# A change to a kernel

A Trainium2 kernel in Tile. Each change is traced through the code before it is run; then its result is given, and at the end why.

## The inputs

From the reference program:

~~~python
D_MODEL = 1024
BATCH = 1
SEQ = 512
DEPTH = 1
GM_GROUPS = 4
GM_DIM = 128
GM_WIDTH = GM_GROUPS * GM_DIM
GM_CHUNK = 128
GDN_HEADS = 4
GDN_DK = 128
GDN_DV = 128
GDN_QK_WIDTH = GDN_HEADS * GDN_DK
GDN_V_WIDTH = GDN_HEADS * GDN_DV
GDN_CONV = 4
GDN_CHUNK = 64
D_MIX = GM_WIDTH + GDN_V_WIDTH
IN_SPLITS = (GM_WIDTH, 2 * GM_WIDTH, 2 * GM_WIDTH + GDN_QK_WIDTH, 2 * GM_WIDTH + 2 * GDN_QK_WIDTH, 2 * GM_WIDTH + 2 * GDN_QK_WIDTH + GDN_V_WIDTH, 2 * GM_WIDTH + 2 * GDN_QK_WIDTH + 2 * GDN_V_WIDTH, 2 * GM_WIDTH + 2 * GDN_QK_WIDTH + 2 * GDN_V_WIDTH + GDN_HEADS)
IN_COLS = IN_SPLITS[-1] + GDN_HEADS
N_EXPERTS = 32
TOP_K = 4
D_FF = D_MODEL
SWIGLU_LIMIT = 7.0
SWIGLU_ALPHA = 1.702
MOE_BLOCK = 256
N_MOD = 6
EPS = 1e-6
kernel_name = 'hybrid_gmlp_gdn_moe_adaln'
_drawn_inputs = setup_inputs
def setup_inputs(seed: int = 0) -> dict:
    key = jax.random.key(seed)
    ks = jax.random.split(key, 24)
    L, D = DEPTH, D_MODEL
    def nrm(k, shape, s):
        return s * jax.random.normal(k, shape, jnp.float32)
    return {
        'x': nrm(ks[0], (BATCH, SEQ, D), 1.0),
        'c': nrm(ks[1], (BATCH, D), 1.0),
        'w_ada': nrm(ks[2], (L, D, N_MOD * D), 0.5 * D ** -0.5),
        'b_ada': nrm(ks[3], (L, N_MOD * D), 0.02),
        'norm1_w': 1.0 + nrm(ks[4], (L, D), 0.05),
        'w_in': nrm(ks[5], (L, D, IN_COLS), D ** -0.5),
        'gm_vnorm_w': 1.0 + nrm(ks[6], (L, GM_GROUPS, GM_DIM), 0.05),
        'gm_w_spatial': nrm(ks[7], (L, GM_GROUPS, GM_CHUNK, GM_CHUNK), GM_CHUNK ** -0.5),
        'gm_b_spatial': 1.0 + nrm(ks[8], (L, GM_GROUPS, GM_CHUNK), 0.1),
        'gdn_conv_w': nrm(ks[9], (L, GDN_CONV, 2 * GDN_QK_WIDTH + GDN_V_WIDTH), GDN_CONV ** -0.5),
        'gdn_a_log': jnp.log(jax.random.uniform(ks[10], (L, GDN_HEADS), jnp.float32, 1.0, 16.0)),
        'gdn_dt_bias': jnp.log(jnp.expm1(jax.random.uniform(ks[11], (L, GDN_HEADS), jnp.float32, 1e-3, 1e-1))),
        'gdn_onorm_w': 1.0 + nrm(ks[12], (L, GDN_DV), 0.05),
        'w_out': nrm(ks[13], (L, D_MIX, D), D_MIX ** -0.5),
        'norm2_w': 1.0 + nrm(ks[14], (L, D), 0.05),
        'w_router': nrm(ks[15], (L, D, N_EXPERTS), D ** -0.5),
        'b_router': nrm(ks[16], (L, N_EXPERTS), 0.01),
        'w_gu': nrm(ks[17], (L, N_EXPERTS, D, 2 * D_FF), D ** -0.5),
        'b_gu': nrm(ks[18], (L, N_EXPERTS, 2 * D_FF), 0.02),
        'w_down': nrm(ks[19], (L, N_EXPERTS, D_FF, D), D_FF ** -0.5),
        'b_down': nrm(ks[20], (L, N_EXPERTS, D), 0.02),
        'norm_f_w': 1.0 + nrm(ks[21], (D,), 0.05),
    }
def setup_inputs(seed=0):
    import zlib
    import numpy as np
    out = dict(_drawn_inputs(seed))
    spreads = {}
    factors = {'norm1_w': 2.702,
     'gm_vnorm_w': 6.891,
     'gm_b_spatial': 2.859,
     'gdn_dt_bias': 3.218,
     'gdn_onorm_w': 5.553,
     'b_router': 36.959,
     'b_gu': 47.136,
     'b_down': 56.497,
     'norm2_w': 6.921}
    for name, (base, spread) in spreads.items():
        noise = np.random.default_rng([zlib.crc32(name.encode()), seed]).standard_normal(out[name].shape)
        drawn = base * np.exp(spread * noise) if base else spread * noise
        out[name] = jnp.asarray(drawn.astype(out[name].dtype))
    for name, factor in factors.items():
        out[name] = (out[name] * factor).astype(out[name].dtype)
    return out
~~~

## The kernel

This version passes the check below. Parts that the changes do not touch are left out, as marked.

~~~python
from contextlib import ExitStack
import concourse.bass as bass
import concourse.tile as tile
from concourse import mybir
F32 = mybir.dt.float32
F32R = mybir.dt.float32r
BF16 = mybir.dt.bfloat16
I32 = mybir.dt.int32
U32 = mybir.dt.uint32
AF = mybir.ActivationFunctionType
OP = mybir.AluOpType
AX = mybir.AxisListType
PSUM = bass.MemoryType.PSUM
DRAM = bass.MemoryType.DRAM
P = 128
SEQ = 512
D = 1024
KC = D // P
NT = SEQ // P
NE = 32
TOPK = 4
EPS = 1e-6
NEG = -1e30
COL_U, COL_GV, COL_Q, COL_K, COL_V, COL_Z, COL_AB = 0, 512, 1024, 1536, 2048, 2560, 3072
N_CHUNK = 8
CH = 64
# ... lines 27 to 32 stand in the diff
def row_bcast(src, offset, n, parts=P):
    return bass.AP(tensor=src.tensor, offset=src.offset + offset, ap=[[0, parts], [1, n]])
def hybrid_block(tc, x, c, w_ada, b_ada, norm1_w, w_in, gm_vnorm_w, gm_w_spatial, gm_b_spatial,
                 gdn_conv_w, gdn_a_log, gdn_dt_bias, gdn_onorm_w, w_out, norm2_w, w_router,
                 b_router, w_gu, b_gu, w_down, b_down, norm_f_w, out, dbg=None, n_exp=NE):
    nc = tc.nc
    V, S, G, T = nc.vector, nc.scalar, nc.gpsimd, nc.tensor
    top = ExitStack()
    const = top.enter_context(tc.tile_pool(name="const", bufs=1, side="left"))
    r0 = top.enter_context(tc.tile_pool(name="r0", bufs=1, side="left"))
    ry = ExitStack()
    yp = ry.enter_context(tc.tile_pool(name="yp", bufs=1, side="right"))
    pps = ExitStack()
    psB = pps.enter_context(tc.tile_pool(name="psB", bufs=8, space=PSUM))
# ... lines 47 to 49 left out
    def mm(o, l, r, start=True, stop=True):
        T.matmul(o, l, r, start=start, stop=stop, skip_group_check=True)
    def bank(shape=None):
        return psB.tile(shape or [P, 512], F32, name="bank", tag="bank")
    def rsqrt(dst, src, pool):
        shp = [P, src.free_size()]
        a = pool.tile(shp, F32, name=f"rs{shp[1]}", bufs=2)
        y = pool.tile(shp, F32, name=f"ry{shp[1]}", bufs=2)
        V.tensor_scalar(a.bitcast(I32), src.bitcast(I32), 1, None, op0=OP.logical_shift_right)
        V.tensor_scalar(y.bitcast(I32), a.bitcast(I32), -1.0, 1597463007.0, op0=OP.mult, op1=OP.add)
        for i in range(3):
            V.scalar_tensor_tensor(a, y, -0.5, y, op0=OP.mult, op1=OP.mult)
            V.tensor_tensor(a, a, src, op=OP.mult)
            V.scalar_tensor_tensor(dst if i == 2 else y, a, 1.5, y, op0=OP.add, op1=OP.mult)
    pro = ExitStack()
    pp = pro.enter_context(tc.tile_pool(name="pro", bufs=1, side="right", reuse_waits="tile"))
    pre = ExitStack()
    pq = pre.enter_context(tc.tile_pool(name="pre", bufs=1, side="right"))
# ... lines 68 to 79 left out
    def load_ada1(half):
        for k in range(KC):
            w = pq.tile([P, 2, 512], F32, name="ada1", bufs=12)
            nc.sync.dma_start(w, w_ada[0, k * P:(k + 1) * P, 0:2048].rearrange(
                "p (s h c) -> p s h c", s=2, h=2)[:, :, half, :])
            ada1[half, k] = w
    load_ada1(0)
    jp = pp.tile([P, P], I32, name="jp")
    G.iota(jp, pattern=[[1, P]], base=0, channel_multiplier=-1)
    ident = const.tile([P, P], F32, name="ident")
    V.tensor_scalar(ident, jp, 0.0, None, op0=OP.is_equal)
    ones = pp.tile([P, P], F32, name="ones")
    V.memset(ones, 1.0)
    one_col = ones[:, 0:1]
    cols_ps = bank([P, 125])
    T.transpose(cols_ps, vt, ident[0:125, 0:125])
    cols = const.tile([P, 125], F32, name="cols")
    V.tensor_copy(cols, cols_ps)
    c_act = const.tile([P, KC], F32, name="c_act")
    S.activation(c_act, cols[:, 0:8], AF.Silu)
    n1c, n2c, onc, bac = cols[:, 8:16], cols[:, 16:24], cols[:, 72:73], cols[:, 73:121]
    def convc(j, blk):
# ... lines 102 to 114 stand in the diff
    def w_cols(c0):
        return w_in[0, :, c0:c0 + 256]
# ... lines 117 to 124 stand in the diff
    n_used = [0]
    def ahead(n):
        while len(ready) < min(n_used[0] + n, len(order)):
            src, i = order[len(ready)]
            f = len(ready) - n_in
            g1f = (f // 2) % 2
            ready.append(load_half(src, i, g1row[:, None, g1f * 512:(g1f + 1) * 512].to_broadcast([P, 2, 512])
                                   if f >= 0 else None))
    def take():
        ahead(3)
        n_used[0] += 1
        return ready[n_used[0] - 1]
    def proj_half(ps, w, i, j):
        hi, lo = w
        js = slice(j * P, (j + 1) * P)
        n = 0
        for a, b in ((hi, hhi), (lo, hhi), (hi, hlo)):
            for k in range(4):
                mm(ps, a[:, k, js], b[:, i * 4 + k, :], start=i == 0 and n == 0, stop=i == 1 and n == 11)
                n += 1
    hT = r0.tile([P, KC, SEQ], F32, name="hT", tag="f16")
# ... lines 146 to 148 left out
        S.activation(sq, xts[t], AF.Square, accum_out=ss[:, t:t + 1])
    V.tensor_scalar(ss, ss, 1.0 / D, EPS, op0=OP.mult, op1=OP.add)
    rsqrt(ss, ss, pq)
    for t in range(NT):
        V.tensor_scalar(xts[t], xts[t], ss[:, t:t + 1], None, op0=OP.mult)
    for kk in range(2):
        for t in range(NT):
            ps = bank([P, 4, P])
            for j in range(4):
                k = kk * 4 + j
                T.transpose(ps[:, j, :], xts[t][:, k * P:(k + 1) * P], ident)
            S.activation(hT[:, kk * 4:kk * 4 + 4, t * P:(t + 1) * P], ps, AF.Copy)
    sel2 = const.tile([P, 2], F32, name="sel2")
    V.tensor_tensor(sel2[:, 0:1], ident[:, 0:1], ident[:, 32:33], op=OP.add)
    V.tensor_tensor(sel2[:, 1:2], ident[:, 64:65], ident[:, 96:97], op=OP.add)
    g1row = pp.tile([P, D], F32, name="g1row")
# ... lines 165 to 167 left out
    hhi = yp.tile([P, KC, SEQ], F32R, name="hhi", tag="hi16")
    hlo = yp.tile([P, KC, SEQ], F32R, name="hlo", tag="lo16")
    def modulate(half):
        mrow = bank()
        for k in range(KC):
            for s_ in range(2):
                g = s_ * 2 + k % 2
                mm(mrow[g * 32:g * 32 + 32, :], c_act[:, k:k + 1].to_broadcast([P, 32]),
                   ada1[half, k][:, s_, :], start=k < 2, stop=k >= KC - 2)
        mrs = pq.tile([P, 512], F32, name="mrs")
        V.tensor_copy(mrs, mrow)
        mc = bank([P, 4, 2])
        for j in range(4):
            mm(mc[:, j, :], mrs[:, j * P:(j + 1) * P], sel2)
        ks = slice(half * 4, half * 4 + 4)
        V.tensor_tensor(sh1[:, ks], mc[:, :, 0], bac[:, half * 4:half * 4 + 4], op=OP.add)
        V.tensor_tensor(s1[:, ks], mc[:, :, 1], bac[:, 8 + half * 4:12 + half * 4], op=OP.add)
        V.scalar_tensor_tensor(s1[:, ks], s1[:, ks], 1.0, n1c[:, ks], op0=OP.add, op1=OP.mult)
        for k in range(half * 4, half * 4 + 4):
            V.tensor_scalar(hT[:, k, :], hT[:, k, :], s1[:, k:k + 1], sh1[:, k:k + 1],
                            op0=OP.mult, op1=OP.add)
            S.activation(hhi[:, k, :], hT[:, k, :], AF.Copy)
            V.tensor_tensor(hlo[:, k, :], hT[:, k, :], hhi[:, k, :].bitcast(F32), op=OP.subtract)
# ... lines 191 to 193 left out
    fps = [bank() for _ in range(6)]
    for f in range(3):
        w = take()
# ... lines 197 to 201 left out
    pre.close()
    gds = ExitStack()
    gd = gds.enter_context(tc.tile_pool(name="gd", bufs=1, side="right", reuse_waits="tile"))
    ivs = ExitStack()
    iv = ivs.enter_context(tc.tile_pool(name="iv", bufs=1, side="right", reuse_waits="tile"))
    jp64 = gd.tile([P, CH], I32, name="jp64")
    V.tensor_copy(jp64[0:64, :], jp[0:64, 0:64])
    V.tensor_copy(jp64[64:128, :], jp[64:128, 64:128])
    tri64 = gd.tile([P, CH], F32, name="tri64")
    V.tensor_scalar(tri64, jp64, 0.0, None, op0=OP.is_ge)
    strict64 = gd.tile([P, CH], F32, name="strict64")
    V.tensor_scalar(strict64, jp64, 0.0, None, op0=OP.is_gt)
    id64 = gd.tile([P, CH], F32, name="id64")
    V.tensor_scalar(id64, jp64, 0.0, None, op0=OP.is_equal)
    mneg = gd.tile([P, CH], BF16, name="mneg")
    V.tensor_scalar(mneg, jp64, 0.0, NEG, op0=OP.is_lt, op1=OP.mult)
    ident_b = gd.tile([P, P], BF16, name="ident_b")
    V.tensor_copy(ident_b, ident)
# ... lines 220 to 224 left out
    V.scalar_tensor_tensor(tribd, jp, 0.0, bd1, op0=OP.is_ge, op1=OP.mult)
    ii = gd.tile([P, 32], I32, name="ii")
    G.iota(ii, pattern=[[1, 32]], base=0, channel_multiplier=0)
    pi = gd.tile([P, 32], I32, name="pi")
    G.iota(pi, pattern=[[0, 32]], base=0, channel_multiplier=1)
    id32 = gd.tile([P, 32], F32, name="id32")
    lvl = gd.tile([P, 5, 32], F32, name="lvl")
# ... lines 232 to 243 left out
    V.tensor_scalar(lvl, lvl, 0.0, None, op0=OP.max)
# ... lines 245 to 250 left out
        t = gd.tile([P, SEQ], F32, name="cv", tag="cv", bufs=3)
        S.activation(t, ps, AF.Copy, scale=convc(3, blk))
# ... lines 253 to 257 left out
    def bc_col(a, n):
        return a[:, :, None].to_broadcast([P, a.shape[1], n])
# ... lines 260 to 280 left out
        G.iota(si, pattern=[[1, 2], [4, 2], [2, 2]], base=0, channel_multiplier=0)
        sp = gd.tile([16, 8], I32, name="sp")
        G.iota(sp, pattern=[[0, 8]], base=0, channel_multiplier=1)
        V.tensor_scalar(sp, sp, 7, None, op0=OP.bitwise_and)
# ... lines 285 to 295 left out
        for ch in range(N_CHUNK):
# ... lines 297 to 306 left out
        V.tensor_scalar(tmp(2), tmp(1), 2.0, None, op0=OP.add)
        V.reciprocal(tmp(3), tmp(2))
        V.tensor_tensor(tmp(4), tmp(1), tmp(3), op=OP.mult)
        V.tensor_tensor(tmp(5), tmp(4), tmp(4), op=OP.mult)
# ... lines 311 to 313 left out
        V.scalar_tensor_tensor(tmp(6), tmp(6), 1.0, tmp(4), op0=OP.add, op1=OP.mult)
        V.tensor_scalar(ga, ga, 0.0, None, op0=OP.max)
        V.scalar_tensor_tensor(ga, tmp(6), 2.0, ga, op0=OP.mult, op1=OP.add)
# ... lines 317 to 320 left out
        S.activation(tmp(7), beta, AF.Exp, scale=-1.0)
        V.tensor_scalar(tmp(7), tmp(7), 1.0, None, op0=OP.add)
# ... lines 323 to 341 left out
    V.tensor_scalar(trif, jp, 0.0, None, op0=OP.is_ge)
    bsp = gd.tile([P, 4, P], F32, name="bsp")
# ... lines 344 to 349 left out
    def ada_rest():
        free = [0, 1, 2, 3]
        steps = [(part, k) for part in range(2, 6) for k in range(KC)]
# ... lines 353 to 359 left out
        for part in range(2, 6):
# ... lines 361 to 400 left out
            if part == 2:
                for half in range(2):
                    fs = slice(half * 512, (half + 1) * 512)
                    ps = bank()
                    mm(ps, ones, acc[:, fs])
                    V.tensor_tensor(g1row[:, fs], g1row[:, fs], ps, op=OP.add)
            elif part == 5:
                for half in range(2):
                    fs = slice(half * 512, (half + 1) * 512)
                    ps = bank()
                    mm(ps, ones, acc[:, fs])
                    V.tensor_tensor(g2f[:, fs], g2f[:, fs], ps, op=OP.add)
            else:
                ps = bank([P, KC])
                for i in range(KC):
                    mm(ps[:, i:i + 1], acc[:, i * P:(i + 1) * P], one_col)
                dst = sh2 if part == 3 else s2
                V.tensor_tensor(dst, ps, bac[:, part * 8:part * 8 + 8], op=OP.add)
                if part == 4:
                    V.scalar_tensor_tensor(s2, s2, 1.0, n2c, op0=OP.add, op1=OP.mult)
            free.append(ab_)
            yield
    background = ada_rest()
    def rep(m, n):
        return m[:, None, :].to_broadcast([P, n, m.shape[1]])
    kT = gd.tile([P, N_CHUNK, 2, 2, CH], F32, name="kT", tag="kz")
    qT = gd.tile([P, N_CHUNK, 2, 2, CH], F32, name="qT")
    vT = gd.tile([P, N_CHUNK, 2, 2, CH], F32, name="vT", tag="vo")
    def proj(use):
        ps = [bank() for _ in range(2)]
        for i in range(2):
            w = take()
            for j in range(2):
                proj_half(ps[j], w, i, j)
                if i:
                    late.append(lambda j=j: use(j, ps[j]))
                yield
    def conv_to(dst, hp, base):
        return lambda hb, ps: conv_silu(ps, base + hp * 2 + hb, dst[:, :, hp, hb, :])
    def first_fill():
        yield from proj(conv_to(qT, 1, 0))
        for hp in range(2):
            yield from proj(conv_to(vT, hp, 8))
    fill_from = [first_fill()]
    late = []
    n_back = 2
    def fill(n):
        for i in range(n):
            if fill_from:
                done = late[:]
                late.clear()
                if next(fill_from[0], fill_from) is fill_from:
                    fill_from.pop(0)
                for f in done:
                    f()
            for _ in range(n_back):
                next(background, None)
# ... lines 458 to 461 left out
    for f in range(3):
        w = take()
        for hb in range(2):
            proj_half(fps[f * 2 + hb], w, 1, hb)
            for g in late:
                g()
            late.clear()
            use = conv_to(*((kT, f, 4) if f < 2 else (qT, 0, 0)))
            late.append(lambda use=use, hb=hb, ps=fps[f * 2 + hb]: use(hb, ps))
# ... lines 471 to 474 left out
    fill(1)
    pw = bank([P, 4, P])
    for g in range(4):
        T.transpose(pw[:, g, :], wsl[:, g, :], ident)
    V.tensor_tensor(wsT, pw, rep(trif, 4), op=OP.mult)
    NC2 = N_CHUNK * 2
    gcf, egf = gcol.rearrange("p c h -> p (c h)"), eg.rearrange("p c h -> p (c h)")
    bef = beta.rearrange("p c h -> p (c h)")
    gt = iv.tile([P, NC2, CH], F32, name="gt", tag="gt")
    dec = gd.tile([P, NC2, CH], F32, name="dec")
    decs = iv.tile([P, NC2, CH], F32, name="decs", tag="xf")
    V.tensor_tensor(gt, bc_col(gaf, CH), rep(tri64, NC2), op=OP.mult)
    for g in range(2):
        gs = slice(g * 8, g * 8 + 8)
        gr = bank([P, 8, CH])
        mm(gr, ident_b, rep(mneg, 8), start=True, stop=False)
        mm(gr, bd1, gt[:, gs, :], start=False, stop=True)
        V.tensor_tensor(dec[:, gs, :], gr, bc_col(gcf[:, gs], CH), op=OP.subtract)
        S.activation(dec[:, gs, :], dec[:, gs, :], AF.Exp)
        G.tensor_tensor(decs[:, gs, :], dec[:, gs, :], rep(strict64, 8), op=OP.mult)
    ssk = gd.tile([P, 2, NC2], F32, name="ssk")
    nrm = gd.tile([P, 7, NC2], F32, name="nrm")
    rk, rq, rki, b2, brk, kd, bkd = (nrm[:, i, :] for i in range(7))
    mt = iv.tile([P, NC2, CH], F32, name="mt", tag="mt")
    scr = iv.tile([P, NC2, CH], F32, name="scr", tag="gt")
    for g in range(2):
        gs = slice(g * 8, g * 8 + 8)
        kk = bank([P, 8, CH])
        for c8 in range(8):
            ch, hp = divmod(g * 8 + c8, 2)
            for hb in range(2):
                mm(kk[hb * 64:hb * 64 + 64, c8, :], kT[:, ch, hp, hb, :], kT[:, ch, hp, hb, :])
        V.tensor_tensor(scr[:, gs, :], kk, rep(id64, 8), op=OP.mult)
        V.tensor_tensor(mt[:, gs, :], kk, decs[:, gs, :], op=OP.mult)
    V.tensor_reduce(ssk[:, 0, :], scr, axis=AX.X, op=OP.add)
    V.tensor_scalar(ssk[:, 0, :], ssk[:, 0, :], EPS, None, op0=OP.add)
    fill(1)
    rsqrt(rk, ssk[:, 0, :], gd)
    V.tensor_tensor(brk, bef, rk, op=OP.mult)
    V.tensor_tensor(b2, brk, rk, op=OP.mult)
    V.tensor_tensor(mt, mt, bc_col(b2, CH), op=OP.mult)
    V.tensor_tensor(rki, ssk[:, 0, :], rk, op=OP.mult)
    V.tensor_tensor(kd, edf, rk, op=OP.mult)
    V.tensor_tensor(bkd, brk, kd, op=OP.mult)
    fill(1)
    md = iv.tile([P, NC2, 32], F32, name="md")
# ... lines 521 to 533 stand in the diff
    for gs in halves:
        turn(gs)
    fill(1)
    for n in range(4):
        p1s = []
        for gs in halves:
            p1 = bank([P, 8, 32])
            p1s.append(p1)
# ... lines 542 to 548 stand in the diff
        p2s = []
        for gs in halves:
            p2 = bank([P, 8, 32])
            p2s.append(p2)
            for c8 in range(8):
                for q in range(4):
                    r = slice(q * 32, q * 32 + 32)
                    mm(p2[r, c8, :], w1[r, gs.start + c8, :], xtd[r, gs.start + c8, :])
        for gs, p2 in zip(halves, p2s):
            V.tensor_tensor(xtd[:, gs, :], xtd[:, gs, :], p2, op=OP.subtract)
            turn(gs)
        fill(1)
    q_lo = [slice(hb * 64, hb * 64 + 32) for hb in range(2)]
    q_hi = [slice(hb * 64 + 32, hb * 64 + 64) for hb in range(2)]
    p1 = bank([P, NC2, 32])
    for cc in range(NC2):
        for a, b in zip(q_lo, q_hi):
            mm(p1[b, cc, :], mt[a, cc, 32:64], xd[a, cc, :])
    for b in q_hi:
        S.activation(w1[b], p1[b], AF.Copy)
    fill(1)
    p2 = bank([P, NC2, 32])
    for cc in range(NC2):
        for a, b in zip(q_lo, q_hi):
            mm(p2[a, cc, :], w1[b, cc, :], xtd[b, cc, :])
    xf = iv.tile([P, NC2, CH], F32, name="xf", tag="xf")
    for b in q_hi:
        V.memset(xf[b, :, 0:32], 0.0)
    for a, b in zip(q_lo, q_hi):
        G.tensor_copy(xf[a, :, 0:32], xtd[a])
        G.tensor_copy(xf[b, :, 32:64], xtd[b])
        V.tensor_scalar(xf[a, :, 32:64], p2[a], -1.0, None, op0=OP.mult)
    xfe = iv.tile([P, NC2, CH], F32, name="xfe", tag="gt")
    xfv = gd.tile([P, NC2, CH], F32, name="xfv")
    V.tensor_tensor(xfe, xf, bc_col(egf, CH), op=OP.mult)
    V.tensor_tensor(xfv, xf, bc_col(rki, CH), op=OP.mult)
    while fill_from:
        fill(1)
    qkt = gd.tile([P, NC2, CH], F32, name="qkt")
    scr = iv.tile([P, NC2, CH], F32, name="scr2", tag="mt")
    for g in range(4):
        gs = slice(g * 4, g * 4 + 4)
        kk = bank([P, 4, 2, CH])
        for c4 in range(4):
            ch, hp = divmod(g * 4 + c4, 2)
            for hb in range(2):
                r = slice(hb * 64, hb * 64 + 64)
                mm(kk[r, c4, 0], qT[:, ch, hp, hb, :], qT[:, ch, hp, hb, :])
                mm(kk[r, c4, 1], kT[:, ch, hp, hb, :], qT[:, ch, hp, hb, :])
        V.tensor_tensor(scr[:, gs, :], kk[:, :, 0, :], rep(id64, 4), op=OP.mult)
        V.tensor_tensor(qkt[:, gs, :], kk[:, :, 1, :], dec[:, gs, :], op=OP.mult)
    V.tensor_reduce(ssk[:, 1, :], scr, axis=AX.X, op=OP.add)
    V.tensor_scalar(ssk[:, 1, :], ssk[:, 1, :], EPS, None, op0=OP.add)
    rsqrt(rq, ssk[:, 1, :], gd)
    G.tensor_tensor(qkt, qkt, bc_col(rk, CH), op=OP.mult)
    ktk = gd.tile([P, NC2, P], F32, name="ktk")
    vtk = gd.tile([P, NC2, P], F32, name="vtk")
    for src, dst in ((kT, ktk), (vT, vtk)):
        for g in range(4):
            pk = bank([P, 4, P])
            for c4 in range(4):
                ch, hp = divmod(g * 4 + c4, 2)
                T.transpose(pk[:, c4, :], src[:, ch, hp].rearrange("p b i -> p (b i)"), ident)
            S.activation(dst[:, g * 4:g * 4 + 4, :], pk, AF.Copy)
    nz = gd.tile([P, 2, NC2, CH], F32, name="nz", tag="kz")
    for g in range(2):
        for hb in range(2):
            r = slice(hb * 64, hb * 64 + 64)
            pz = bank([P, 8, CH])
            for c8 in range(8):
                mm(pz[:, c8, :], ktk[r, g * 8 + c8, :], xfe[r, g * 8 + c8, :])
            S.activation(nz[:, hb, g * 8:g * 8 + 8, :], pz, AF.Copy, scale=-1.0)
    ivs.close()
    xp = top.enter_context(tc.tile_pool(name="xp", bufs=1, side="left", reuse_waits="tile"))
# ... lines 623 to 627 left out
    V.tensor_copy(sel_i, ident[0:96, 0:96])
# ... lines 629 to 631 left out
    def bias_parts():
        for q in range(6):
            src = b_down[0, :, (q - 4) * 512:(q - 3) * 512] if q > 3 else b_gu[0, :, q * 512:(q + 1) * 512]
            bf = gd.tile([96, 512], F32, name="bf", tag="cv", bufs=3)
# ... lines 636 to 638 left out
            yield
            V.tensor_copy(bo, bf)
            V.tensor_tensor(bf[0:64], bf[0:64], bo[0:64], op=OP.subtract)
            V.tensor_copy(bo[0:64], bf[0:64])
            yield
            V.tensor_tensor(bf[0:32], bf[0:32], bo[0:32], op=OP.subtract)
            V.tensor_copy(bo[0:32], bf[0:32])
            yield
    for _ in background:
        pass
    yy = r0.tile([P, KC, SEQ], F32, name="yy", tag="f16")
    ya, yb = yy[:, 0:4], yy[:, 4:8]
    yhi = yp.tile([P, KC, SEQ], F32R, name="yhi", tag="hi16")
    ylo = yp.tile([P, KC, SEQ], F32R, name="ylo", tag="lo16")
# ... lines 653 to 660 stand in the diff
        pgs = [bank([P, 2, 256]) for _ in range(2)]
        for i in range(2):
            hi, lo = take()
            for t in range(NT):
                n = 0
                for a, b in ((hhi, hi), (hhi, lo), (hlo, hi)):
                    for k in range(4):
                        mm(pgs[t // 2][:, t % 2, :], a[:, i * 4 + k, t * P:(t + 1) * P], b[:, k, :],
                           start=i == 0 and n == 0 and t % 2 == 0, stop=i == 1 and n == 11)
                        n += 1
                if t % 2:
                    yield
        def norm():
            for tp in range(2):
                gv = gd.tile([P, 2, 2, P], F32, name="gv", bufs=2)
                S.activation(gv.rearrange("p t a b -> p t (a b)"), pgs[tp], AF.Gelu)
                gsq = gd.tile([P, 4, P], F32, name="gsq")
                gss = gd.tile([P, 4], F32, name="gss", bufs=2)
                gvf = gv.rearrange("p t a b -> p (t a) b")
                V.tensor_tensor(gsq, gvf, gvf, op=OP.mult)
                V.tensor_reduce(gss, gsq, axis=AX.X, op=OP.add)
                V.tensor_scalar(gss, gss, 1.0 / P, EPS, op0=OP.mult, op1=OP.add)
                rsqrt(gss, gss, gd)
                V.tensor_tensor(gvf, gvf, bc_col(gss, P), op=OP.mult)
                then.append((half, tp * 2 * P, gv))
        late.append(norm)
    def gate_mix(half, t0, gv):
        pz = bank([P, 2, 2, P])
# ... lines 689 to 701 stand in the diff
        n = 0
        for i, (hi, lo) in enumerate(w):
            for a, b in ((yhi, hi), (ylo, hi), (yhi, lo)):
                for k in range(2):
                    mm(ps, a[:, part * 4 + i * 2 + k, ts], b[:, k, :], start=n == 0, stop=n == 11)
                    n += 1
# ... lines 708 to 732 stand in the diff
                late.append(out_mm(0, w, f, t))
                yield
    fill_from.append(second_fill())
    background = bias_parts()
    n_back = 1
    st = gd.tile([P, 2, 2, P], F32, name="st")
    oo = gd.tile([P, NC2, P], F32, name="oo", tag="vo")
# ... lines 740 to 745 stand in the diff
        po = bank([P, 2, 2, P])
        vk = gd.tile([P, 2, P], F32, name="vk", bufs=2)
        vn = gd.tile([P, 2, P], F32, name="vn", bufs=2)
        for hb, hp in pairs:
            mm(pv[rows[hb], hp, :], xfv[rows[hb], ch * 2 + hp, :], vtk[rows[hb], ch * 2 + hp, :],
               start=hp == 0, stop=ch == 0)
        if ch:
            for hb, hp in pairs:
                mm(pv[rows[hb], hp, :], nz[:, hb, ch * 2 + hp, :], st[:, hb, hp, :], start=False, stop=True)
        V.tensor_tensor(vk, pv, bc_col(bkd[:, c2], P), op=OP.mult)
        fill(1)
        if ch:
            for hb, hp in pairs:
                mm(po[rows[hb], 0, hp, :], qT[:, ch, hp, hb, :], st[:, hb, hp, :])
        V.tensor_tensor(vn, pv, bc_col(brk[:, c2], P), op=OP.mult)
        if ch < N_CHUNK - 1:
            for hb in range(2):
                ps = bank([P, 2, P])
                for hp in range(2):
                    mm(ps[:, hp, :], ktk[rows[hb], ch * 2 + hp, :], vk[rows[hb], hp, :])
                if ch:
                    for hp in range(2):
                        V.scalar_tensor_tensor(st[:, hb, hp, :], st[:, hb, hp, :], egl[:, hb, ch, hp:hp + 1],
                                               ps[:, hp, :], op0=OP.mult, op1=OP.add)
                else:
                    V.tensor_copy(st[:, hb], ps)
        fill(2)
        for hb, hp in pairs:
            mm(po[rows[hb], 1, hp, :], qkt[rows[hb], ch * 2 + hp, :], vn[rows[hb], hp, :])
        if ch:
            for hp in range(2):
                S.activation(oo[:, ch * 2 + hp, :], po[:, 0, hp, :], AF.Copy, scale=eg[:, ch, hp:hp + 1])
            V.tensor_tensor(oo[:, c2, :], oo[:, c2, :], po[:, 1], op=OP.add)
        else:
            V.tensor_copy(oo[:, c2, :], po[:, 1])
# ... lines 781 to 809 stand in the diff
    inv = xp.tile([P, NT], F32, name="inv")
    posm = xp.tile([P, NT, NE], F32, name="posm")
    wts = xp.tile([P, NT, TOPK], F32, name="wts")
    slots = xp.tile([P, NT, TOPK], I32, name="slots")
    cnt = xp.tile([1, NE], I32, name="cnt")
    offs = xp.tile([1, NE], I32, name="offs")
    cls = xp.tile([1, NE], I32, name="cls")
# ... lines 817 to 822 left out
    moe_sb = ExitStack()
    wpa = moe_sb.enter_context(tc.tile_pool(name="wpa", bufs=1, side="left", reuse_waits="tile"))
    ring = [wpa.tile([P, 2048], F32, name=f"ring{i}") for i in range(N_EARLY)]
    ids = {0: 0}
    def load_chunk(i):
        p, j = divmod(i, 12)
        if p >= n_exp:
            return
        t = ring[i % N_RING]
        e = bass.ds(ids[p], 1) if p else slice(0, 1)
        if j < KC:
            nc.sync.dma_start(t, w_gu[0, e, j * P:(j + 1) * P, :].rearrange("e p c -> (e p) c"))
        else:
            j -= KC
            nc.sync.dma_start(t.rearrange("p (k c) -> p k c", k=2),
                              w_down[0, e, j * 256:(j + 1) * 256, :].rearrange("e (k p) c -> p (e k) c", p=P))
    op = ExitStack()
    ow = op.enter_context(tc.tile_pool(name="ow", bufs=1, side="left", reuse_waits="tile"))
    iota_i = ow.tile([P, P], I32, name="iota_i")
    G.iota(iota_i, pattern=[[1, P]], base=0, channel_multiplier=0)
# ... lines 843 to 846 left out
    V.tensor_scalar(strict_b, jp, 0.0, None, op0=OP.is_gt)
# ... lines 848 to 851 left out
    wr = ow.tile([P, KC, NE], F32, name="wr")
    S.dma_start(wr, w_router[0].rearrange("(k p) e -> p k e", p=P))
    wr2 = ow.tile([P, KC, NE], F32, name="wr2")
    V.tensor_tensor(wr2, wr, s2[:, :, None].to_broadcast([P, KC, NE]), op=OP.mult)
    lb = ow.tile([P, NE], F32, name="lb")
    S.dma_start(lb, row_bcast(b_router, 0, NE))
    lps = bank([P, NE])
# ... lines 859 to 866 stand in the diff
    def norm2(t):
        xt = ow.tile([P, D], F32, name="xt", bufs=2)
        ss = ow.tile([P, 2], F32, name="ss2", bufs=2)
        S.activation(xt, x2[t], AF.Square, accum_out=ss[:, 0:1])
        V.tensor_scalar(ss[:, 0:1], ss[:, 0:1], 1.0 / D, EPS, op0=OP.mult, op1=OP.add)
        rsqrt(ss[:, 1:2], ss[:, 0:1], ow)
        V.tensor_scalar(xt, x2[t], ss[:, 1:2], None, op0=OP.mult)
        V.tensor_tensor(inv[:, t:t + 1], ss[:, 0:1], ss[:, 1:2], op=OP.mult)
        xns.append(xt)
    def parts(t):
        S.activation(xhi[:, t, :], xns[t], AF.Copy)
        xlo[t] = xp.tile([P, D], F32R, name=f"xlo{t}", tag=f"x2_{t}")
        G.tensor_tensor(xlo[t], xns[t], xhi[:, t, :].bitcast(F32), op=OP.subtract)
    def logits(t):
        xnT = ow.tile([P, KC, P], F32, name="xnT", bufs=2)
        for kk in range(2):
            ps = bank([P, 4, P])
            for j in range(4):
                k = kk * 4 + j
                T.transpose(ps[:, j, :], xns[t][:, k * P:(k + 1) * P], ident)
            S.activation(xnT[:, kk * 4:kk * 4 + 4, :], ps, AF.Copy)
        lps = bank([P, NE])
        for k in range(KC):
            mm(lps, xnT[:, k, :], wr2[:, k, :], start=k == 0, stop=k == KC - 1)
        lg = ow.tile([P, NE], F32, name="lg", bufs=2)
        V.tensor_tensor(lg, lps, lb, op=OP.add)
        if dbg is not None and "lg" in dbg:
            G.dma_start(dbg["lg"][t * P:(t + 1) * P, :], lg)
        mx = ow.tile([P, 8], F32, name="mx", bufs=4)
        ix = ow.tile([P, 8], U32, name="ix", bufs=2)
        V.max(mx, lg)
        V.max_index(ix, mx, lg)
        V.tensor_copy(ixf[:, t, :], ix[:, 0:TOPK])
        m = ow.tile([P, NE], F32, name="m", bufs=4)
        V.tensor_scalar(m, iota32, ixf[:, t, 0:1], None, op0=OP.is_equal)
        for k in range(1, TOPK):
            V.scalar_tensor_tensor(m, iota32, ixf[:, t, k:k + 1], m, op0=OP.is_equal, op1=OP.add)
        V.tensor_copy(mb[:, t, :], m)
        return mx, m
    def places(t, m):
        for u in range(t):
            mm(pos_ps[:, t, :], ones_b, mb[:, u, :], start=u == 0, stop=False)
        mm(pos_ps[:, t, :], strict_b, mb[:, t, :], start=t == 0, stop=True)
        V.scalar_tensor_tensor(posm[:, t, :], pos_ps[:, t, :], 1.0, m, op0=OP.add, op1=OP.mult)
        V.tensor_scalar(posm[:, t, :], posm[:, t, :], -1.0, None, op0=OP.add)
    def weights(t, mx):
        nm = ow.tile([P, 8], F32, name="nm", bufs=2)
        V.tensor_scalar(nm[:, 0:1], mx[:, 0:1], -1.0, None, op0=OP.mult)
# ... lines 915 to 947 stand in the diff
    V.tensor_scalar(clsf, cnt_ps[0:1, :], 32.0, None, op0=OP.is_gt)
    for b in (64.0, 96.0, 128.0, 160.0):
        V.scalar_tensor_tensor(clsf, cnt_ps[0:1, :], b, clsf, op0=OP.is_gt, op1=OP.add)
    V.tensor_copy(cls, clsf)
    V.tensor_copy(cntf, cnt_ps)
    for t in range(NT):
        weights(t, routed[t][0])
    if dbg is not None and "x2" in dbg:
        for t in range(NT):
# ... lines 957 to 959 left out
            G.dma_start(dbg["x2"][:, t, :], xd_)
    man.__exit__(None, None, None)
    op.close()
    pps.close()
    if not n_exp:
        moe_sb.close()
        top.close()
        return
    mp = moe_sb.enter_context(tc.tile_pool(name="mp", bufs=2, side="right", reuse_waits="tile"))
    psT2 = moe.enter_context(tc.tile_pool(name="psT2", bufs=2, space=PSUM))
    psG = moe.enter_context(tc.tile_pool(name="psG", bufs=6, space=PSUM))
    dp = moe.enter_context(tc.tile_pool(name="dp", bufs=1, space=DRAM))
    n_rows = SEQ * TOPK
    y_rows = dp.tile([n_rows + CAP, D], F32, name="y_rows")
    def row_slice(row, n):
        return slice(row, row + n) if isinstance(row, int) else bass.ds(row, n)
    def gather(pcol, n, h):
# ... lines 977 to 980 left out
        for b in range(2):
# ... lines 982 to 985 left out
            S.activation(xg[:, b, :], gp_, AF.Copy)
        def finish(b):
            tp = psT2.tile([P, 4, P], F32, name="t")[:, :, 0:n]
            for j in range(4):
                T.transpose(tp[:, j], xg[:, b, j * P:(j + 1) * P], ident[0:n, 0:n])
            cs = slice(b * 4, b * 4 + 4)
# ... lines 992 to 995 left out
    def split_w(w):
        hi = mp.tile([P, 512], F32R, name="whi", bufs=SPLIT_BUFS)
        lo = mp.tile([P, 512], F32R, name="wlo", bufs=SPLIT_BUFS)
        S.activation(hi, w, AF.Copy)
        n_split[0] += 1
        (V if n_split[0] % POOL_EVERY else G).tensor_tensor(lo, w, hi.bitcast(F32), op=OP.subtract)
        return hi, lo
# ... lines 1003 to 1014 left out
    class Unit:
# ... lines 1016 to 1021 left out
        def gu_start(self):
            n, w = self.n, self.w
            ps = [psG.tile([P, 512], F32, name="gu") for _ in range(2 if n == 64 else 1)]
            if n == 64:
                self.gate, self.up = ps[0], ps[1]
            else:
                self.gate, self.up = ps[0][:, 0:w], ps[0][:, w:2 * w]
            self.both = None if n == 64 else ps[0].rearrange("p (i c) -> p i c", i=2)
# ... lines 1030 to 1044 left out
        def turn(self):
            nj = self.w // P
            t = psG.tile([P, 4, P], F32, name="gu")[:, 0:nj]
            for j in range(nj):
                T.transpose(t[:, j, :], self.a[:, j * P:(j + 1) * P], ident)
            self.at = mp.tile([P, 4, P], F32, name="at", tag="hx", bufs=1)[:, 0:nj]
            S.activation(self.at, t, AF.Copy)
# ... lines 1052 to 1055 left out
        def down_start(self):
            self.dn = psG.tile([P, 512], F32, name="gu")[:, 0:self.w]
# ... lines 1058 to 1069 left out
    class Wide:
# ... lines 1071 to 1074 left out
        def gu_start(self):
            self.gu = [psG.tile([P, 512], F32, name="gu")[0:self.n] for _ in range(4)]
            for c in range(4):
                mm(self.gu[c], self.lsel, b3[:, c * 512:(c + 1) * 512], True, False)
        def gu_chunk(self, k, wt):
            hh, hl = self.h[k]
            for c in range(4):
                hi, lo = split_w(wt[:, c * 512:(c + 1) * 512])
# ... lines 1083 to 1086 left out
        def turn(self):
            n = self.n
            self.at = mp.tile([P, KC, P], F32R, name="ati", bufs=1)[:, :, 0:n]
            self.al = mp.tile([P, KC, P], F32R, name="atl", bufs=1)[:, :, 0:n]
            for c in range(2):
                t = psG.tile([P, 4, P], F32, name="gu")[:, :, 0:n]
                for j in range(4):
                    T.transpose(t[:, j, :], self.a[:, (c * 4 + j) * P:(c * 4 + j + 1) * P], ident[0:n, 0:n])
                cs = slice(c * 4, c * 4 + 4)
                S.activation(self.at[:, cs, :], t, AF.Copy)
                V.tensor_tensor(self.al[:, cs, :], t, self.at[:, cs, :].bitcast(F32), op=OP.subtract)
        def down_start(self):
            self.dn = [psG.tile([P, 512], F32, name="gu")[0:self.n] for _ in range(2)]
            for c in range(2):
                mm(self.dn[c], self.lsel, b3[:, 2 * D + c * 512:2 * D + (c + 1) * 512], True, False)
        def down_chunk(self, f, src):
            for c in range(2):
                hi, lo = split_w(src[:, c * 512:(c + 1) * 512])
# ... lines 1105 to 1182 left out
        V.scalar_tensor_tensor(key, cntf, 32.0, io, op0=OP.mult, op1=OP.subtract)
# ... lines 1184 to 1187 left out
        V.scalar_tensor_tensor(tmp, key, a, one, op0=OP.is_gt, op1=OP.mult, accum_out=b)
        V.tensor_scalar(a, b, 2.0, 3.0, op0=OP.mult, op1=OP.add)
        V.tensor_scalar(c, b, -2.0, 60.0, op0=OP.mult, op1=OP.add)
        V.tensor_tensor(a, a, c, op=OP.min)
        V.tensor_scalar(c, b, -1.0, 31.0, op0=OP.mult, op1=OP.add)
        V.scalar_tensor_tensor(a, c, 1.0, a, op0=OP.min, op1=OP.max)
        V.tensor_scalar(o_pm, io, a, None, op0=OP.is_equal)
# ... lines 1195 to 1210 left out
    def order_slots():
        pt = psT2.tile([P, 4, P], F32, name="t")[0:NE]
# ... lines 1213 to 1302 left out
        S.activation(sq, a, AF.Square, accum_out=ss)
        V.tensor_scalar(ss, ss, 1.0 / D, EPS, op0=OP.mult, op1=OP.add)
        rsqrt(ss, ss, fp)
        V.scalar_tensor_tensor(a, a, ss, nf, op0=OP.mult, op1=OP.mult)
# ... lines 1307 to 1313 left out
def kernel(**inputs):
# ... lines 1315 to 1319 left out
    for name in _INS:
        a = _np.ascontiguousarray(inputs[name])
        arrays[f"in_{name}_dram"] = a
        args.append(nc.dram_tensor(f"in_{name}_dram", a.shape, mybir.dt.from_np(a.dtype),
                                   kind="ExternalInput").ap())
    for i, (shape, dtype) in enumerate(_OUTS):
        args.append(nc.dram_tensor(f"out_{i}_dram", shape, mybir.dt.from_np(_np.dtype(dtype)),
# ... lines 1327 to 1331 left out
~~~

## The check

Each version is built for the chip and then run in the instruction-level simulator with its race detector on. The run must end, and the outputs must be finite and agree with the reference within bounds. A version can fail by a data race, a semaphore race, a deadlock, NaN or inf, wrong values, a read of memory that it has not written, or a refusal by the build. The simulator fills memory that was never written with NaN and refuses most reads of bytes that still belong to an earlier tile. Tile gives a tile its slot at its first write; tiles of one tag take their slots in the order in which the code first writes them, while other ready work may be reordered; a deadlock over slots is found when the kernel is built.

## Change 1, to the kernel above

~~~diff
--- before.py
+++ after.py
@@ -27,6 +27,9 @@
 CAP = 512
 UNIT = 64
 N_RING = 13
+N_W = 4
+N_STAGE = 2
+N_MS = 3
 N_EARLY = 8
 SPLIT_BUFS = 3
 POOL_EVERY = 1000
@@ -102,13 +105,13 @@
         return cols[:, 24 + j * 12 + blk:25 + j * 12 + blk]
     def load_half(src, i, mul=None):
         nk = src.shape[0] // P // 2
-        w = pp.tile([P, 1024], F32, name="w", bufs=3)
+        w = pp.tile([P, 1024], F32, name="w", bufs=N_STAGE)
         w3 = w.rearrange("p (k c) -> p k c", k=nk)
         nc.sync.dma_start(w3, src[i * nk * P:(i + 1) * nk * P, :].rearrange("(k p) c -> p k c", p=P))
         if mul is not None:
             G.tensor_tensor(w3, w3, mul, op=OP.mult)
-        hi = pp.tile([P, 1024], F32R, name="whi", bufs=3)
-        lo = pp.tile([P, 1024], F32R, name="wlo", bufs=3)
+        hi = pp.tile([P, 1024], F32R, name="whi", bufs=N_W)
+        lo = pp.tile([P, 1024], F32R, name="wlo", bufs=N_W)
         S.activation(hi, w, AF.Copy)
         G.tensor_tensor(lo, w, hi.bitcast(F32), op=OP.subtract)
         return hi.rearrange("p (k c) -> p k c", k=nk), lo.rearrange("p (k c) -> p k c", k=nk)
@@ -117,8 +120,8 @@
     def w_mix(part, f):
         return w_out[0, part * 512:(part + 1) * 512, f * 512:(f + 1) * 512]
     order = [(w_cols(c0), i) for i in range(2) for c0 in (COL_K, COL_K + 256, COL_Q)]
-    order += [(w_cols(c0), i) for c0 in (COL_Q + 256, COL_V, COL_V + 256, COL_U, COL_U + 256, COL_GV, COL_GV + 256,
-                                         COL_Z, COL_Z + 256) for i in range(2)]
+    order += [(w_cols(c0), i) for c0 in (COL_Q + 256, COL_V, COL_V + 256, COL_Z, COL_Z + 256, COL_GV, COL_GV + 256,
+                                         COL_U, COL_U + 256) for i in range(2)]
     n_in = len(order)
     order += [(w_mix(part, f), i) for part in range(2) for f in range(2) for i in range(2)]
     ready = []
@@ -521,13 +524,14 @@
     xtd = iv.tile([P, NC2, 32], F32, name="xtd")
     xd = iv.tile([P, NC2, 32], F32, name="xd")
     w1 = iv.tile([P, NC2, 32], F32, name="w1")
-    ms = iv.tile([P, 4, NC2, 32], F32, name="ms")
+    ms = []
     V.tensor_scalar(md, mt[:, :, 0:32], qm[:, 0:1], None, op0=OP.mult)
     V.scalar_tensor_tensor(md, mt[:, :, 32:64], qm[:, 1:2], md, op0=OP.mult, op1=OP.add)
     V.tensor_tensor(xtd, md, rep(lvl[:, 0, :], NC2), op=OP.mult)
     V.scalar_tensor_tensor(xtd, xtd, -1.0, rep(id32, NC2), op0=OP.mult, op1=OP.add)
     for n in range(4):
-        G.tensor_tensor(ms[:, n], md, rep(lvl[:, n + 1, :], NC2), op=OP.mult)
+        ms.append(iv.tile([P, NC2, 32], F32, name="ms", bufs=N_MS))
+        G.tensor_tensor(ms[n], md, rep(lvl[:, n + 1, :], NC2), op=OP.mult)
     def turn(gs):
         V.transpose(xd[:, gs, :].rearrange("p c i -> p (c i)"), xtd[:, gs, :].rearrange("p c i -> p (c i)"))
     halves = [slice(0, 8), slice(8, 16)]
@@ -542,7 +546,7 @@
             for c8 in range(8):
                 for q in range(4):
                     r = slice(q * 32, q * 32 + 32)
-                    mm(p1[r, c8, :], ms[r, n, gs.start + c8, :], xd[r, gs.start + c8, :])
+                    mm(p1[r, c8, :], ms[n][r, gs.start + c8, :], xd[r, gs.start + c8, :])
         for gs, p1 in zip(halves, p1s):
             S.activation(w1[:, gs, :], p1, AF.Copy)
         fill(1)
@@ -653,8 +657,18 @@
     def split_y(k):
         S.activation(yhi[:, k, :], yy[:, k, :], AF.Copy)
         V.tensor_tensor(ylo[:, k, :], yy[:, k, :], yhi[:, k, :].bitcast(F32), op=OP.subtract)
-    def gelu_to(half):
-        return lambda j, ps: S.activation(ya[:, half * 2 + j, :], ps, AF.Gelu)
+    def split_yt(t):
+        ts = slice(t * P, (t + 1) * P)
+        S.activation(yhi[:, 4:8, ts], yb[:, :, ts], AF.Copy)
+        V.tensor_tensor(ylo[:, 4:8, ts], yb[:, :, ts], yhi[:, 4:8, ts].bitcast(F32), op=OP.subtract)
+    def gelu_times(half):
+        def use(j, ps):
+            k = half * 2 + j
+            u = gd.tile([P, SEQ], F32, name="gu", tag="cv", bufs=3)
+            S.activation(u, ps, AF.Gelu)
+            V.tensor_tensor(ya[:, k, :], ya[:, k, :], u, op=OP.mult)
+            split_y(k)
+        return use
     def silu_to(half):
         return lambda j, ps: S.activation(yb[:, half * 2 + j, :], ps, AF.Silu)
     def gate_value(half, then):
@@ -689,13 +703,10 @@
         for t in range(2):
             for j in range(2):
                 mm(pz[:, j, t, :], gv[:, t, j, :], wsT[:, half * 2 + j, :])
-        zt = gd.tile([P, 2, 2, P], F32, name="zt", tag="gsq")
         for j in range(2):
             g = half * 2 + j
-            V.scalar_tensor_tensor(zt[:, j], pz[:, j], cols[:, 121 + g:122 + g],
-                                   rep(bsp[:, g, :], 2), op0=OP.mult, op1=OP.add)
-        yv = ya[:, half * 2:half * 2 + 2, t0:t0 + 2 * P]
-        V.tensor_tensor(yv, yv, zt.rearrange("p a t s -> p a (t s)"), op=OP.mult)
+            V.scalar_tensor_tensor(ya[:, g, t0:t0 + 2 * P].rearrange("p (t s) -> p t s", t=2), pz[:, j],
+                                   cols[:, 121 + g:122 + g], rep(bsp[:, g, :], 2), op0=OP.mult, op1=OP.add)
     def out_mm(part, w, f, t):
         ts, fs = slice(t * P, (t + 1) * P), slice(f * 512, f * 512 + 512)
         ps = bank()
@@ -708,25 +719,17 @@
         return lambda: V.tensor_tensor(x2[t][:, fs], x2[t][:, fs], ps, op=OP.add)
     def second_fill():
         for half in range(2):
-            yield from proj(gelu_to(half))
+            yield from proj(silu_to(half))
         then = []
         yield from gate_value(0, then)
-        n = 0
-        for _ in gate_value(1, then):
-            yield
-            n += 1
-            if n in (3, 4):
-                gate_mix(*then.pop(0))
-        n = 0
-        for half in range(2):
-            for _ in proj(silu_to(half)):
+        for steps in (gate_value(1, then), proj(gelu_times(0))):
+            n = 0
+            for _ in steps:
                 yield
                 n += 1
-                if n in (3, 4):
+                if n in (2, 3):
                     gate_mix(*then.pop(0))
-                elif 5 <= n:
-                    split_y(n - 5)
-        split_y(3)
+        yield from proj(gelu_times(1))
         for f in range(2):
             w = [take(), take()]
             for t in range(NT):
@@ -740,6 +743,26 @@
     sso = gd.tile([P, NC2], F32, name="sso")
     rows = [slice(0, 64), slice(64, 128)]
     pairs = [(hb, hp) for hb in range(2) for hp in range(2)]
+    on = gd.tile([P, 2, NC2], F32, name="on")
+    V.tensor_scalar(on[:, 0, :], rq, float(P) ** -0.5, None, op0=OP.mult)
+    V.tensor_tensor(on[:, 1, :], on[:, 0, :], on[:, 0, :], op=OP.mult)
+    def out_norm(t):
+        gs = slice(t * 4, t * 4 + 4)
+        on0, on1 = on[:, 0, gs], on[:, 1, gs]
+        V.tensor_tensor(on1, on1, sso[:, gs], op=OP.mult)
+        V.tensor_scalar(on1, on1, 1.0 / P, EPS, op0=OP.mult, op1=OP.add)
+        rsqrt(on1, on1, gd)
+        V.tensor_tensor(on0, on0, on1, op=OP.mult)
+        V.tensor_tensor(oo[:, gs, :], oo[:, gs, :], bc_col(on0, P), op=OP.mult)
+        def turn():
+            pt = bank([P, 2, 4, CH])
+            for c4 in range(4):
+                T.transpose(pt.rearrange("p a b i -> p (a b i)")[:, c4 * P:(c4 + 1) * P], oo[:, t * 4 + c4, :], ident)
+            for c in range(2):
+                t0 = (t * 2 + c) * CH
+                V.scalar_tensor_tensor(yb[:, :, t0:t0 + CH], pt[:, c], onc, yb[:, :, t0:t0 + CH],
+                                       op0=OP.mult, op1=OP.mult)
+        return turn
     for ch in range(N_CHUNK):
         c2 = slice(ch * 2, ch * 2 + 2)
         pv = bank([P, 2, P])
@@ -781,29 +804,28 @@
         for hp in range(2):
             osq = gd.tile([P, P], F32, name="osq", bufs=2)
             S.activation(osq, oo[:, ch * 2 + hp, :], AF.Square, accum_out=sso[:, ch * 2 + hp:ch * 2 + hp + 1])
+        fill(1)
+        if ch % 2:
+            turn_o = out_norm(ch // 2)
+            if ch < N_CHUNK - 1:
+                late.append(turn_o)
+        if ch == N_CHUNK - 2:
+            split_yt(0)
+            split_yt(1)
     while fill_from:
         fill(1)
     for f in late:
         f()
     for _ in background:
         pass
-    on = gd.tile([P, 2, NC2], F32, name="on")
-    V.tensor_scalar(on[:, 0, :], rq, float(P) ** -0.5, None, op0=OP.mult)
-    V.tensor_tensor(on[:, 1, :], on[:, 0, :], on[:, 0, :], op=OP.mult)
-    V.tensor_tensor(on[:, 1, :], on[:, 1, :], sso, op=OP.mult)
-    V.tensor_scalar(on[:, 1, :], on[:, 1, :], 1.0 / P, EPS, op0=OP.mult, op1=OP.add)
-    rsqrt(on[:, 1, :], on[:, 1, :], gd)
-    V.tensor_tensor(on[:, 0, :], on[:, 0, :], on[:, 1, :], op=OP.mult)
-    for g in range(4):
-        gs = slice(g * 4, g * 4 + 4)
-        V.tensor_tensor(oo[:, gs, :], oo[:, gs, :], bc_col(on[:, 0, gs], P), op=OP.mult)
-        pt = bank([P, 2, 4, CH])
-        for c4 in range(4):
-            T.transpose(pt.rearrange("p a b i -> p (a b i)")[:, c4 * P:(c4 + 1) * P], oo[:, g * 4 + c4, :], ident)
-        for c in range(2):
-            t0 = (g * 2 + c) * CH
-            V.scalar_tensor_tensor(yb[:, :, t0:t0 + CH], pt[:, c], onc, yb[:, :, t0:t0 + CH],
-                                   op0=OP.mult, op1=OP.mult)
+    split_yt(2)
+    w = [take() for _ in range(4)]
+    adds = []
+    for t in range(3):
+        adds.append(out_mm(1, w[0:2], 0, t))
+        if t == 0:
+            turn_o()
+            split_yt(3)
     gds.close()
     xhi = r0.tile([P, NT, D], F32R, name="xhi", tag="f16")
     xlo = [None] * NT
@@ -859,8 +881,6 @@
     for k in range(KC):
         mm(lps, sh2[:, k:k + 1].to_broadcast([P, P]), wr[:, k, :], start=k == 0, stop=k == KC - 1)
     V.tensor_tensor(lb, lb, lps, op=OP.add)
-    for k in range(4, KC):
-        split_y(k)
     pos_ps = bank([P, NT, NE])
     cnt_ps = bank([NE, NE])
     xns = []
@@ -915,33 +935,32 @@
         S.activation(nm[:, 4:8], mx[:, 0:4], AF.Exp, bias=nm[:, 0:1], accum_out=nm[:, 1:2])
         V.reciprocal(nm[:, 2:3], nm[:, 1:2])
         V.tensor_scalar(wts[:, t, :], nm[:, 4:8], nm[:, 2:3], None, op0=OP.mult)
-    w = [take(), take()]
-    adds = [out_mm(1, w, 0, t) for t in range(NT)]
-    w = [take(), take()]
     for i in range(N_EARLY):
         load_chunk(i)
     routed = []
+    def route(t):
+        routed.append(logits(t))
+        parts(t)
+        if t:
+            places(t - 1, routed[t - 1][1])
     for t in range(NT):
-        adds.append(out_mm(1, w, 1, t))
-        adds.pop(0)()
-    pro.close()
-    ry.close()
-    wpb = moe_sb.enter_context(tc.tile_pool(name="wpb", bufs=1, side="right", reuse_waits="tile"))
-    ring += [wpb.tile([P, 2048], F32, name=f"ring{i}") for i in range(N_EARLY, N_RING)]
-    for i in range(N_EARLY, min(N_RING, 12)):
-        load_chunk(i)
-    for t in range(NT):
+        if t == NT - 1:
+            adds.append(out_mm(1, w[0:2], 0, t))
         adds[t]()
+        out_mm(1, w[2:4], 1, t)()
+        if t == NT - 1:
+            pro.close()
+            ry.close()
+            wpb = moe_sb.enter_context(tc.tile_pool(name="wpb", bufs=1, side="right", reuse_waits="tile"))
+            ring += [wpb.tile([P, 2048], F32, name=f"ring{i}") for i in range(N_EARLY, N_RING)]
+            for i in range(N_EARLY, min(N_RING, 12)):
+                load_chunk(i)
         norm2(t)
-        if t:
-            routed.append(logits(t - 1))
-            parts(t - 1)
         if t > 1:
-            places(t - 2, routed[t - 2][1])
-    routed.append(logits(NT - 1))
-    parts(NT - 1)
-    for t in (NT - 2, NT - 1):
-        places(t, routed[t][1])
+            route(t - 2)
+    route(NT - 2)
+    route(NT - 1)
+    places(NT - 1, routed[NT - 1][1])
     for t in range(NT):
         mm(cnt_ps, ones_b[:, 0:NE], mb[:, t, :], start=t == 0, stop=t == NT - 1)
     V.tensor_copy(cnt, cnt_ps[0:1, :])
~~~

### Trace

1. Hunks in order.
- Constants `N_W = 4`, `N_STAGE = 2`, `N_MS = 3`.
- `load_half`: tag `w` goes from 3 to 2 slots, `whi` and `wlo` from 3 to 4.
- `order`: now Z, GV, U.
- `ms`: one tile becomes four tiles of tag `ms` on 3 slots; the matmul reads `ms[n]`.
- New `split_yt`; `gelu_times` replaces `gelu_to` and uses tag `cv`.
- `gate_mix` writes `ya` directly; `zt` goes.
- `second_fill` is reordered.
- `on` and `out_norm` come ahead of the chunk loop; tag `bank`, `yb`, `oo`, `sso`.
- Chunk loop: one more `fill(1)`, `out_norm`, `split_yt(0)`, `split_yt(1)`.
- Tail: four `take()`, three open `out_mm` banks before `gds.close()`.
- `split_y(4..7)` goes; routing loop rewritten.

2. Weight slots. Entries 0-5 are the prologue, 6-11 `first_fill`, 12-15 Z, 16-19 GV, 20-23 U, 24-27 part 0, 28-31 part 1. This matches the new consumer order silu, gate_value, gelu. `take` with `n_used = n` traces loads up to entry n+2. Entry e reuses the slot of e-4, so readers of e-4 must not depend on e. Part 0, f=0: taking 24 and 25 loads up to 27, reusing 23, already read. f=1: taking 26 and 27 loads 28 and 29, reusing 24 and 25, whose matmuls are already traced. Tail: the takes load 30 and 31 onto the slots of 26 and 27, traced earlier. Entries 28-31 fill exactly four slots. Tag `w` is released after `hi` and `lo` are written. No slot cycle here. Space: -4 KiB, +8 KiB in `pp`, -2 KiB in `iv`; the total cannot be formed.

3. `ms` on 3 slots. `ms[3]` is traced before the readers of `ms[0]`, and its write needs `ms[0]` released by the n=0 `p1` matmuls. Those need `xd` from `turn` (VectorE) and a bank. Does anything before them need GpSimd work queued behind `ms[3]`? One `fill(1)` lies between. Counting next calls of `first_fill`: four printed fills reach at most the Q projection and the start of V; lines 458-461 and 471-474 are left out. The weights for those matmuls were loaded two takes ahead, so their `lo` writes precede `ms[3]`, unless a take falls in that fill, and its new load is only read two halves later. Other ready work may be reordered as well. `ada_rest` lines 361-400 are left out. No printed cycle.

4. Fill calendar. Each chunk has 4 fills, 32 in all; call n falls in chunk (n-1)//4. A callback appended in call n runs at the end of call n+1. Calls 1-4: Z half 0, silu of `yb[:,0]`, `yb[:,1]` in calls 4 and 5. Calls 5-8: Z half 1, silu in calls 8 and 9. `gate_value` yields 4 times: calls 9-12, `norm(0)` appended in 13, run at the end of 14. Calls 13-16 are the steps of `gate_value(1)`.

5. `then.pop(0)` with `n in (2, 3)`. `n += 1` follows the yield: n=1 in call 14, n=2 in call 15, n=3 in call 16. `norm(0)` ran at the end of 14, so two entries exist. In call 17 n=4, the generator ends, appends `norm(1)`, and U half 0 step 1 runs. `norm(1)` runs at the end of 18; n=2 comes in call 19, n=3 in 20. Both pops find entries.

6. `ya` writers before readers. Half 0 is written in calls 15-16, half 1 in 19-20, covering tokens 0-511. `gelu_times(0)`: step 3 in call 19 and step 4 in call 20, uses in 20 and 21 for k=0,1. Half 1: calls 21-24, uses in 24 and 25 for k=2,3. Every multiply finds the mix already written.

7. First `out_mm(0, w, 0, 0)`. The line `late.append(out_mm(0, w, f, t))` traces the matmuls at once; only the add is deferred. Call 24 runs step 4 of `proj(gelu_times(1))` and appends the use for j=1, k=3. Call 25 takes `done = late[:]`, then runs `next(...)`. `proj` ends, `w = [take(), take()]` runs, and `out_mm(0, w, 0, 0)` is traced inside that `next`. Its matmuls read `a[:, part * 4 + i * 2 + k, ts]`: for i=1, k=1 that is `yhi[:, 3, 0:128]` and `ylo[:, 3, 0:128]`. Only afterwards does `for f in done: f()` run the use that calls `split_y(3)`. The old code had `split_y(3)` directly before the loop; the new code has no yield or flush in its place.

8. Does another writer cover those bytes? `split_y` writes `yhi[:, k, :]` for k=0,1,2 in calls 20, 21, 24. `split_yt` writes only blocks 4:8 and is first called at the end of chunk 6, after call 28. So at call 25 block 3 of `yhi` and `ylo` has no writer under those names. The tiles share tags `hi16` and `lo16` with `hhi` and `hlo`, one slot each, so the bytes still hold `hhi[:, 3]` and `hlo[:, 3]`. In trace order the read precedes the write of `split_y(3)`, so the write is ordered after the read. Every schedule that gets there reads the earlier tile's bytes.

9. Is that point reached? `yhi` is first written in call 20 by `split_y(0)`, while `hhi` is read by U half 1 matmuls traced in calls 21-24. The write must wait for `hhi`'s release. Do those matmuls depend on it? They need entries 22 and 23, whose `hi` copies on ScalarE were traced at takes 20 and 21 (calls 17, 19), before the split. Their banks are allocated in call 21 from 8 slots. Chunk 5 allocates pv, po, two projection banks, two state banks, and `pt` for t=1 came in call 17. The slots they reuse belong to chunk 4 tiles and U half 0's banks, whose gelu reads do not need `yhi`. The tag `cv` tile `u` is released by the multiply before `split_y`. The `yhi` and `ylo` writes lack a slot and other ready work may pass them. No cycle follows from the printed lines, though strict in-order issue on ScalarE or VectorE would make one possible.

10. `out_norm`. t=0 is traced after call 8, its turn runs in call 9 from `done`. The silu for `yb[:,3]` was appended in call 8, earlier in the same list, so it runs first. Turns for t=1, 2 run in calls 17 and 25. `split_yt(0)` and `(1)` after call 28 follow their turns. `rsqrt(on1, on1, gd)` writes `dst` only last. `sso[:, gs]` is written by both chunks first.

11. Remaining places. Part 0 ends in calls 25-32, with the last add flushed after the loop. `split_yt(3)` follows `turn_o()`; t=3 is multiplied later. Banks in the tail: three held adds, `pos_ps`, `cnt_ps`, plus short-lived ones, within 8. `xt` has `bufs=2`, but `norm2(2)` is traced before `route(0)`, which reads `xns[0]`; its write waits for `logits(0)` and `parts(0)`. `parts(0)` writes `xhi` (tag `f16`, free once `yy` is split) and `xlo[0]` on tag `x2_0`, which needs `x2[0]` released after `norm2(0)`. Neither needs `xt` of t=2, so reordering resolves it.

12. Weighing. The stale read of `yhi[:, 3, 0:128]` and `ylo[:, 3, 0:128]` in steps 7-8 is certain on every schedule. A build deadlock from the delayed `yhi` slot, `ms[3]` or `xt` is possible but not shown by printed lines, and a space refusal cannot be summed. The forecast is a refused read of bytes still belonging to `hhi`.

Verdict before the run: it reads memory that it has not written, or goes out of bounds (chance of passing: 4 in 100).

### Result

The version read memory that it had not written, or went out of bounds.

~~~text
RuntimeError: Attempt to read data for sbuf tensor yhi_1991 (id: 181) accessed memory that's potentially conflicting with
  - hhi_197 (line 171, 
~~~

## Trying a fix

Steps 7 and 8 found it: `yhi_1991` is read by `out_mm(0, w, 0, 0)` before `split_y(3)`, while the bytes belong to `hhi_197` (line 171; the message is cut there). The deferred use must be flushed first; one `yield` after `proj(gelu_times(1))` supplies that.

~~~diff
--- before.py
+++ after.py
@@ -731,4 +731,5 @@
                     gate_mix(*then.pop(0))
         yield from proj(gelu_times(1))
+        yield
         for f in range(2):
             w = [take(), take()]
~~~

Call 25 now stops at the bare `yield`, and its flush runs `split_y(3)`. The part 0 matmuls follow in calls 26 to 33; call 33 and the final flush fall in `while fill_from`. No tile or space is added, and the weight slots keep their order. The failing version was built, so a new slot cycle is unlikely. A race or wrong values hidden behind the first fault remain possible. Chance of passing: 87 in 100.

The patched version passed the check.

The run confirms that flushing `split_y(3)` before the first part 0 read passes the check; the patched version was not run on a chip. The patch cures the fault. It gives up one fill slot inside the chunk loop: the last part 0 step moves from call 32 to call 33, in `while fill_from`. The change is otherwise kept whole.

## Why change 1 failed

The rule comes from the code and the message: a read traced before its tile's write of those bytes gets the slot's earlier contents. In the kernel before the change, `split_y(3)` stood directly before the loop, so the write was traced before any part 0 read.

By the code a chip would be harmed too (not run): `hhi` and `hlo` data would enter `x2` for tokens 0-127, columns 0-511.

The trace in hindsight. Steps 7 and 8 decided it, and a recount confirms their calendar, with `split_y` in calls 20, 21, 24, 25 and the first `split_yt` after call 28.

Step 3 rested on left-out lines. Step 9 guessed at slot reuse and left the two `pz` banks of calls 19 and 20 out of its count. Its "allocated in call 21" holds only for the `bank()` calls: the second projection bank is first written, and so gets its slot, by the matmuls of call 22. Step 2 could not total the space.

The failing version built and ran up to the refused read, so there was no space refusal and no slot deadlock over `yhi`, `ms[3]` or `xt`. The patched version keeps those lines and passed, so no second fault lay behind the first in this check.

To carry over. When a direct call such as `split_y(3)` moves into a callback deferred through `late`, number the `fill` calls and check that the callback is traced before the first instruction that reads its output. The last callback of a `proj` must be flushed before a reader that the same generator traces directly; one more `yield`, beyond the one in `proj`, is one way to do that.
